# A change to a kernel

A Trainium2 kernel in Tile. Each change is traced through the code before it is run; then its result is given, and at the end why.

## The inputs

From the reference program:

~~~python
D_MODEL = 1024
BATCH = 1
SEQ = 512
DEPTH = 1
N_META = 16
EPS = 1e-6
ATT_HEADS = 8
ATT_HEAD_DIM = 64
ATT_WIDTH = ATT_HEADS * ATT_HEAD_DIM
Q_BLOCK = 128
HGRN_HEADS = 8
HGRN_K = 128
HGRN_V = 128
HGRN_KEY_WIDTH = HGRN_HEADS * HGRN_K
HGRN_WIDTH = HGRN_HEADS * HGRN_V
HGRN_CHUNK = 64
N_GROUPS = 4
EXPERTS_PER_GROUP = 8
N_EXPERTS = N_GROUPS * EXPERTS_PER_GROUP
TOP_K = 2
EXPERT_FF = 512
MOE_BLOCK = 128
IN_SIZES = (ATT_WIDTH, ATT_WIDTH, ATT_WIDTH, ATT_HEADS, HGRN_KEY_WIDTH, HGRN_KEY_WIDTH, HGRN_WIDTH, HGRN_WIDTH, D_MODEL, D_MODEL)
IN_WIDTH = sum(IN_SIZES)
D_FF = 2816
FOURIER_GROUPS = 8
FOURIER_GROUP_DIM = 64
D_FOURIER = FOURIER_GROUPS * FOURIER_GROUP_DIM
D_SCONV = 512
SCONV_WIDTH = 3
DN_HEADS = 4
DN_HEAD_DIM = 128
D_DN = DN_HEADS * DN_HEAD_DIM
DN_CONV_WIDTH = 3
CHUNK = 64
N_BRANCH = 3
PROJ_SIZES = (D_FOURIER, 3 * D_SCONV, 3 * D_DN, D_DN, 2 * DN_HEADS, 2 * DN_HEADS, N_BRANCH * D_MODEL)
_drawn_inputs = setup_inputs
def setup_inputs(seed=0):
    out = dict(first_inputs(seed))
    for name, value in second_inputs(seed + 1).items():
        if name != "x":
            out[name + "_2"] = value
    return out
def setup_inputs(seed=0):
    import zlib
    import numpy as np
    out = dict(_drawn_inputs(seed))
    spreads = {}
    factors = {'hgrn_norm_w': 3.416, 'b_router_group': 6.093, 'b_router_expert': 4.662, 'dn_norm_2': 3.91}
    for name, (base, spread) in spreads.items():
        noise = np.random.default_rng([zlib.crc32(name.encode()), seed]).standard_normal(out[name].shape)
        drawn = base * np.exp(spread * noise) if base else spread * noise
        out[name] = jnp.asarray(drawn.astype(out[name].dtype))
    for name, factor in factors.items():
        out[name] = (out[name] * factor).astype(out[name].dtype)
    return out
~~~

## The kernel

This version passes the check below. Parts that the changes do not touch are left out, as marked.

~~~python
import numpy as np
from contextlib import ExitStack
from itertools import chain
import concourse.bass as bass
import concourse.tile as tile
from concourse import mybir
F32 = mybir.dt.float32
F32R = mybir.dt.float32r
I32 = mybir.dt.int32
U8 = mybir.dt.uint8
BF = mybir.dt.bfloat16
AF = mybir.ActivationFunctionType
OP = mybir.AluOpType
AX = mybir.AxisListType
PSUM = bass.MemoryType.PSUM
P = 128
D = 1024
KT = D // P
NM = 16
S = 512
NT = S // P
T = NM + S
HT = T // 2
EPS = 1e-6
LN_EXP_SET = 6
HEADS = 8
NE = 32
ROWS = 64
OVER = 8
CAP = ROWS
# ... lines 31 to 36 stand in the diff
    VC[_name] = (_n, _w)
    _n += _w
VC_N = _n
VR = {}
_n = 0
for _name, _w in (("br", 36), ("alog", 8), ("dtb", 8), ("nffn", 1024), ("nfinal", 1024), ("g0", 1024)):
    VR[_name] = (_n, _w)
    _n += _w
VR_N = VR["nffn"][0]
def fourier_tables():
    n = np.arange(HT)[None, :]
    tok = np.zeros((P, 2, 5, HT))
    for r in range(2):
        t = 2 * np.arange(HT)[:, None] + r
        a = 2.0 * np.pi * ((t * n) % T) / T
        for j, f in enumerate((np.cos(a), -np.sin(a))):
# ... lines 53 to 58 left out
    for j, f in enumerate((np.cos(a), np.sin(a))):
# ... lines 60 to 62 left out
def shape_constants():
# ... lines 64 to 66 left out
    f = {
        "ident": (p == c),
# ... lines 69 to 72 left out
    fm = {
        "iota": np.broadcast_to(np.arange(256)[None, :], (P, 256)),
        "iotam": np.broadcast_to(np.arange(NE)[None, :] - 64, (P, NE)),
        "g256": np.broadcast_to(4096 - 256 * np.arange(8)[None, :], (P, 8)),
        "slotid": p + 128 * np.arange(NE // 2)[None, :] - 4096,
# ... lines 78 to 87 left out
    for d in (f, fm, fd):
        off, cols, n = {}, [], 0
        for k, v in d.items():
            v = np.asarray(v, np.float32)
            off[k] = (n, v.shape[1])
            cols.append(v)
            n += v.shape[1]
        arrays.append(np.ascontiguousarray(np.concatenate(cols, 1)))
        offs.append(off)
    return arrays, offs
class Builder:
    def __init__(self, nc, tc, io, es, dbg=None):
        self.nc, self.tc, self.io, self.es, self.dbg = nc, tc, io, es, dbg or {}
        self.uid = 0
        self.last_act = None
    def pool(self, name, bufs, es=None, **kw):
        if kw.get("space") is not bass.MemoryType.DRAM:
            kw.setdefault("reuse_waits", "tile")
        return (es or self.es).enter_context(self.tc.tile_pool(name=name, bufs=bufs, **kw))
    def nm(self, s):
        self.uid += 1
        return f"{s}_{self.uid}"
    def t(self, pool, shape, dt=F32, tag=None, name=None):
        n = name or tag
        return pool.tile(list(shape), dt, tag=tag or name, name=self.nm(n))
# ... lines 113 to 119 left out
        self.C = {}
# ... lines 121 to 147 left out
    def constants(self, pool, j):
        src = self.io[f"consts{j}"]
# ... lines 150 to 160 left out
    def pg(self):
        return self.ptile("g", [P, 2, 512])
    def px(self):
        return self.ptile("x", [P, 2, 512])
    def p1(self):
        return self.ptile("s", [P, 512])
# ... lines 167 to 179 left out
    def after(self, i, j):
        self.tc.add_manual_dep(
            i.ins, j.ins.name, mybir.DependencyInfo(mybir.DependencyClass.NoSync, mybir.DependencyReason.DATA), reason="table")
# ... lines 183 to 190 left out
    def slab(self, src, r0, kt, c0, ncol, pool=None, share=False):
# ... lines 192 to 195 left out
        raw = v(wp.tile([P, self.WF], F32, tag="raw", name=self.nm("raw"), bufs=2 if pool else self.raws))
        hi = v(self.t(wp, (P, self.WF), F32R, tag="whi"))
        lo = v(self.t(wp, (P, self.WF), F32R, tag="wlo"))
# ... lines 199 to 210 left out
    def run(steps):
        for _ in steps:
            pass
    def mm3_steps(self, outs, w, kt, c0, m, x, slices, step=2):
        nc = self.nc
        wh, wl = w
# ... lines 217 to 226 left out
    def split(self, hi, lo, src):
        self.nc.scalar.copy(hi, src)
        self.nc.vector.tensor_tensor(lo, src, hi.bitcast(F32), OP.subtract)
    def gemm(self, src, r0, kt, c0, ncols, x, full, evac, slabw=256, big=False):
# ... lines 231 to 236 left out
    def slabs(self, src, r0, kt, c0, ncols):
        wd = min(ncols, self.WF // kt // P * P)
        nxt = self.slab(src, r0, kt, c0, wd)
        for s0 in range(0, ncols, wd):
            w = nxt
            for m in range(0, wd, P):
                if m + P == wd and s0 + wd < ncols:
                    nxt = self.slab(src, r0, kt, c0 + s0 + wd, wd)
                yield w, m, (s0 + m) // P
# ... lines 246 to 262 left out
        nc, tc, io = self.nc, self.tc, self.io
# ... lines 264 to 317 left out
    def interleave(a, b, ratio):
        end = object()
# ... lines 320 to 326 left out
    def mixers(self, es, oes, tiles):
        nc, io, u = self.nc, self.io, self.u
# ... lines 329 to 346 left out
        self.filled, self.hg, self.at, self.late = set(), {}, {}, None
# ... lines 348 to 350 left out
        some = lambda n: [self.gate_item(*g) for _, g in zip(range(n), gates)]
# ... lines 352 to 371 left out
        end = object()
        cores = [hgrn(), att()]
        acc = 0.0
        while cores:
            for c in list(cores):
                if next(c, end) is end:
                    cores.remove(c)
                    if len(cores) == 1:
                        assert self.pairs == 4
                        aes.close()
                        xp = self.gh = self.pool("b1a", 1, oes)
# ... lines 383 to 391 left out
    def filler(self, items):
# ... lines 393 to 398 left out
        nxt = load()
        while nxt:
            f, key, w = nxt
            nxt = load()
            yield from f(w)
            self.filled.add(key)
            nxt = nxt or load()
# ... lines 406 to 408 left out
    def gate_item(self, n, m):
        nc = self.nc
        def ev(p):
# ... lines 412 to 419 left out
            def end():
# ... lines 421 to 425 left out
    def flush(self, after=None):
        end, self.late = self.late, None
# ... lines 428 to 435 left out
        def tile(shape, tag, full, ev):
            def f(w):
                x = self.t(self.aw, shape, tag=tag)
                st.append(x)
                return self.tile_steps(w, KT, 0, self.u, full, lambda p: ev(x, p), not full)
            return f
# ... lines 442 to 463 left out
    def att_setup(self, ap_, es):
        nc, io, C, V = self.nc, self.io, self.C, self.V
# ... lines 466 to 469 left out
        with ExitStack() as e2:
# ... lines 471 to 491 left out
            pr, pm = self.p1(), self.p1()
            nc.tensor.transpose(pm[:8, :NM], ct[:NM, 0], C["ident"][:NM, :NM])
            for i in range(NT):
                nc.tensor.transpose(pr[:8, i * P : (i + 1) * P], ct[:, 1 + i], C["ident"])
# ... lines 496 to 523 left out
    def to_token_major(self, pool, p, dst, j):
# ... lines 525 to 527 left out
        pt, pm = self.p1(), self.p1()
        for i in range(NT):
            nc.tensor.transpose(pt[:, i * P : (i + 1) * P], vf[:, NM + i * P : NM + (i + 1) * P], self.C["ident"])
        nc.tensor.transpose(pm[:NM, :P], vf[:, :NM], self.C["ident"])
# ... lines 532 to 534 left out
        nc, C, cd, ct = self.nc, self.C, self.cd, self.ct
# ... lines 536 to 569 left out
                    nc.tensor.transpose(tp[:, b * P : (b + 1) * P], lg[:, NM + b * P : NM + (b + 1) * P], C["ident"])
                tm = tp[:, 384:] if i < 3 else self.p1()[:, :P]
                nc.tensor.transpose(tm[:NM], lg[:, :NM], C["ident"])
# ... lines 573 to 606 left out
    def hgrn_pair(self, wk, j0, q, vt):
        nc, C, V = self.nc, self.C, self.V
# ... lines 609 to 623 left out
        def small(kx, qx, k0, level):
            pp = self.p1()
            pv = pview(pp, 64)
# ... lines 627 to 640 left out
        while w <= 256:
# ... lines 642 to 659 left out
            elif w == 64:
                pp = self.p1()
                pv = pview(pp, w)
# ... lines 663 to 667 left out
            elif w == 128:
# ... lines 669 to 672 left out
                nc.scalar.copy(sc1, pp[:, :].rearrange("p (m b t) -> p m b t", m=2, b=2))
            else:
                for m in (0, 1):
# ... lines 676 to 678 left out
                    nc.scalar.copy(sc2[:, m], pp[:, :].rearrange("p (b t) -> p b t", b=2))
            yield
            if w == 32:
                for r in (0, 64):
                    nc.scalar.copy(scd[r : r + 64, :, :, r : r + 64], scc[r : r + 64])
            for lo, n in (((0, T),) if w <= 8 else ((NM, S),)):
                pL, pR = halves(pre, lo, n, w)
                sL, sR = halves(suf, lo, n, w)
# ... lines 687 to 691 left out
        qk = wk.tile([P, 2, S], F32, tag="qk", name=self.nm("qk"), bufs=2)
        km = self.t(wk, (P, 2, NM), tag="km")
        e = wk.tile([P, 2, S], F32, tag="e", name=self.nm("e"), bufs=2)
# ... lines 695 to 698 left out
        for m in (0, 1):
# ... lines 700 to 702 left out
            nc.scalar.copy(scm, pp[:NM, :])
            po = self.p1()
            vs = slice(m * P, (m + 1) * P)
# ... lines 706 to 711 left out
            e = wk.tile([P, 2, S], F32, tag="e", name=self.nm("e"), bufs=2)
# ... lines 713 to 720 left out
    def block1_out(self, es):
        nc, io = self.nc, self.io
        fm = lambda d: d.rearrange("(k p) t -> p k t", p=P)
        self.dump("o_a", self.oa, fm)
        wk = self.pool("b1ow", 2, es)
        for w, c, m in self.slabs(io["w_hgrn_out"], 0, KT, 0, D):
            ga = self.t(wk, (P, S), tag="g0")
            nc.sync.dma_start(ga, self.gd[1, m * P : (m + 1) * P])
            gb = self.t(wk, (P, S), tag="g2")
            nc.sync.dma_start(gb, self.gd[2, m * P : (m + 1) * P])
            def ev(p):
                nc.vector.tensor_tensor(gb, gb, p, OP.mult)
                nc.vector.tensor_tensor(ga, ga, gb, OP.add)
                self.split(self.mx[0][:, m], self.mx[1][:, m], ga)
            if m == KT - 1:
# ... lines 736 to 750 stand in the diff
        nc, io, h2 = self.nc, self.io, self.h2
        mh, ml = self.mx
        nc.sync.dma_start(h2, io["x"].rearrange("(i p) d -> p i d", p=P))
# ... lines 754 to 760 stand in the diff
                    for c in range(2):
                        nc.tensor.matmul(acc[i][c], xx[:, k, t], ww[:, c * 512 : (c + 1) * 512],
                                         start=k == 0 and n == 0, stop=k == KT - 1 and n == 2)
            if k == 0:
                yield
        for i in range(NT):
            if i < 2:
                nc.vector.tensor_tensor(self.two(h2[:, i]), self.two(h2[:, i]), big[i], OP.add)
            else:
                for c in range(2):
                    x = h2[:, i, c * 512 : (c + 1) * 512]
                    nc.vector.tensor_tensor(x, x, acc[i][c], OP.add)
        self.dump("h2", h2, lambda d: d.rearrange("(i p) d -> p i d", p=P))
    def pow_rstd(self, dst, ss, scale=1.0 / D):
# ... lines 775 to 777 left out
    def first_of(self, eq, idx, t, x, mx, n):
        nc = self.nc
        b3 = lambda a: a.unsqueeze(2).to_broadcast([P, NT, n])
        iota = lambda k: self.C[k][:, :n].unsqueeze(1).to_broadcast([P, NT, n])
        nc.vector.tensor_tensor(eq, x, b3(mx), OP.is_equal)
        nc.vector.scalar_tensor_tensor(t, eq, -64.0, iota("iota"), OP.mult, OP.add)
        nc.vector.tensor_reduce(idx, t, AX.X, OP.min)
        nc.vector.tensor_tensor(eq, iota("iotam"), b3(idx), OP.is_equal)
    def route(self, rp):
        nc, io, C, V = self.nc, self.io, self.C, self.V
# ... lines 788 to 790 left out
        eb = ExitStack()
        bp = self.pool("routeb", 1, eb, side="right")
        nf = self.t(bp, (P, D), name="nffn")
        nc.sync.dma_start(nf, io["vrow"][:, VR_N : VR_N + D])
# ... lines 795 to 797 left out
        trib = self.t(bp, (P, P), BF, name="tribf")
        nc.vector.tensor_copy(trib, C["tri"][:, 7 : 7 + P])
        oneb = self.t(rp, (P, P), BF, name="onebf")
# ... lines 801 to 805 left out
        for i in range(NT):
            pt = self.pg()
            for k in range(KT):
                nc.tensor.transpose(pt[:, k // 4, (k % 4) * P : (k % 4 + 1) * P], h2[:, i, k * P : (k + 1) * P], C["ident"])
            vT = bp.tile([P, 2, 512], F32, tag="vT", name=self.nm("vT"), bufs=2)
            nc.scalar.copy(vT[:, 0], pt[:, 0])
            nc.vector.tensor_copy(vT[:, 1], pt[:, 1])
# ... lines 813 to 815 left out
            sq = bp.tile([P, D], F32, tag="sq", name=self.nm("sq"), bufs=1)
            nc.scalar.activation(sq, h2[:, i], AF.Square, accum_out=ss[:, i : i + 1])
# ... lines 818 to 820 left out
        for i in range(NT):
            v = bp.tile([P, D], F32, tag="v", name=self.nm("v"), bufs=2)
            if i < 2:
                stt(v, h2[:, i], rs[:, i : i + 1], nf, OP.mult, OP.mult)
            else:
                nc.scalar.mul(v, h2[:, i], rs[:, i : i + 1])
# ... lines 827 to 838 left out
        ts(gt, goh, 1.0, 3.0e38, OP.subtract, OP.mult)
        x = self.t(bp, (P, NT, NE), name="x")
# ... lines 841 to 843 left out
        E = self.t(bp, (P, 2, NT, NE), name="E")
        et = self.t(bp, (P, NT, NE), name="et")
# ... lines 846 to 848 left out
        self.first_of(E[:, 0], idx[:, 0], et, x, m[:, 0], NE)
        stt(x, E[:, 0], -3.0e38, x, OP.mult, OP.add)
        red(m[:, 1], x, AX.X, OP.max)
        self.first_of(E[:, 1], idx[:, 1], et, x, m[:, 1], NE)
        M = self.t(rp, (P, NT, NE), BF, name="M")
# ... lines 854 to 856 left out
        for j in range(1, NT):
            nc.tensor.matmul(pp[:, j * NE : P], oneb, M[:, : NT - j].rearrange("p i e -> p (i e)"), start=False, stop=j == NT - 1)
# ... lines 859 to 869 left out
        last = tt(keyg, key0.rearrange("p a b -> p (a b)").unsqueeze(1).to_broadcast([P, 8, 2 * NT]),
           C["g256"].unsqueeze(2).to_broadcast([P, 8, 2 * NT]), OP.add)
        self.key, self.place, self.keyg = key, place, keyg
        eb.close()
        yield
        ge = self.t(rp, (P, NT, 4), name="ge")
        self.after(tt(ge, g, b3(gm, 4), OP.subtract), last)
# ... lines 877 to 880 left out
        ex = self.t(rp, s4, name="ex")
        self.after(tt(ex, m[:, 1], m[:, 0], OP.subtract), last)
# ... lines 883 to 890 left out
        rows = []
        for n, src in enumerate((key0, gates)):
            r = self.t(kp, (P, 2, S), name=f"row{n}")
            for a in range(2):
                pr = self.p1()
                for i in range(NT):
                    nc.tensor.matmul(pr[:, i * P : (i + 1) * P], src[:, a, i : i + 1].to_broadcast([P, P]), C["ident"], start=True, stop=True)
                nc.scalar.copy(r[:, a], pr[:, :])
            rows.append(r)
        self.rows = rows
        pm = self.p1()
        for i in range(NT):
            nc.tensor.matmul(pm[:, :NE], oneb, M[:, i], start=i == 0, stop=i == NT - 1)
        cnt = self.t(rp, (P, 1), name="cnt")
# ... lines 905 to 939 stand in the diff
        more = [x[:, c] for x in (self.pg(), self.pg()) for c in range(2)] if last else []
        for n in range(2 * NT):
            i, c = n % NT, n // NT
# ... lines 943 to 1082 stand in the diff
        y = y[:ROWS].rearrange("p (c d) -> p c d", c=2)
        rd, kk, kr, kb = (b[:, 896 + 8 * n : 904 + 8 * n].rearrange("p (a i) -> p a i", a=2) for n in range(4))
        rr, base = b[:, 928:929], b[:, 929:930]
        with tc.If(count > CAP):
            ts(rd, self.place, float(CAP), None, OP.is_ge)
            for k in range(2, -(-S // CAP)):
                stt(rd, self.place, float(k * CAP), rd, OP.is_ge, OP.add)
            stt(kk, rd, -float(CAP), self.key, OP.mult, OP.add)
            ts(kk, kk, 4096.0, None, OP.add)
            nc.vector.memset(rr, 0.0)
            with tc.For_i(CAP, count, CAP):
                ts(rr, rr, 1.0, None, OP.add)
                ts(kr, rd, rr, None, OP.is_equal)
                stt(kr, kk, 131072.0, kr, OP.add, OP.mult)
                ts(kr, kr, -131072.0, None, OP.add)
                nc.vector.memset(base, 0.0)
                with tc.For_i(0, NE, 1) as e:
                    ts(kb, kr, base, None, OP.subtract)
                    ts(base, base, float(ROWS), None, OP.add)
                    for i in range(NT):
                        io_ = C["iota"][:, :ROWS]
                        ka, kc = (kb[:, n, i : i + 1] for n in range(2))
                        ga, gb = (self.gates[:, n, i : i + 1] for n in range(2))
                        ts(og[:, i], io_, ka, None, OP.is_equal)
                        ts(ow[:, i], og[:, i], ga, None, OP.mult)
                        ts(t, io_, kc, None, OP.is_equal)
                        tt(og[:, i], og[:, i], t, OP.add)
                        stt(ow[:, i], t, gb, ow[:, i], OP.mult, OP.add)
                    for k in range(KT):
                        pt = self.p1()
                        for i in range(NT):
                            for hl in range(2):
                                nc.tensor.matmul(pt[:, :ROWS], self.v[hl][:, i, k * P : (k + 1) * P].bitcast(F32), og[:, i], start=i == 0 and hl == 0, stop=i == NT - 1 and hl == 1)
                        nc.vector.tensor_copy(xT[:, k], pt[:, :ROWS])
                    ph = self.pg()
                    for k in range(KT):
                        nc.sync.dma_start(w, io["w_expert_in"][bass.ds(e, 1), k * P : (k + 1) * P, :].rearrange("o p d -> p (o d)"))
                        for c in range(2):
                            nc.tensor.matmul(ph[:ROWS, c, :], xT[:, k], w[:, c * 512 : (c + 1) * 512], start=k == 0, stop=k == KT - 1)
                    nc.scalar.activation(hu, ph[:ROWS, 0], AF.Silu)
                    tt(hu, hu, ph[:ROWS, 1], OP.mult)
                    pt = self.p1()
                    for k in range(4):
                        nc.tensor.transpose(pt[:, k * ROWS : (k + 1) * ROWS], hu[:, k * P : (k + 1) * P], C["ident"][:ROWS, :ROWS])
                    nc.vector.tensor_copy(hT, pt[:, : 4 * ROWS].rearrange("p (k s) -> p k s", k=4))
                    py = self.pg()
                    for k in range(4):
                        nc.sync.dma_start(w, io["w_expert_out"][bass.ds(e, 1), k * P : (k + 1) * P, :].rearrange("o p d -> p (o d)"))
                        for c in range(2):
                            nc.tensor.matmul(py[:ROWS, c, :], hT[:, k], w[:, c * 512 : (c + 1) * 512], start=k == 0, stop=k == 3)
                    nc.vector.tensor_copy(y, py[:ROWS])
                    pt = self.p1()
                    for i in range(NT):
                        nc.tensor.transpose(pt[:ROWS, i * P : (i + 1) * P], ow[:, i], C["ident"])
                    nc.vector.tensor_copy(oT, pt[:ROWS])
                    for i in range(NT):
                        pa = self.pg()
# ... lines 1140 to 1142 left out
    def enter(self, xt, tp, rs, split):
        nc, h2 = self.nc, self.h2
        ss = self.t(tp, (P, 2, NT), name="css")
        for j in range(0, NT, 2):
            col = lambda a, n, i: a[:, n, i : i + 1]
            sq = lambda x, n, i: nc.scalar.activation(tp.tile([P, D], BF, tag="sq", name=self.nm("sq"), bufs=1), x, AF.Square, accum_out=col(ss, n, i))
            for i in range(j, j + 2):
                q = sq(h2[:, i], 0, i)
                if i == 0:
                    for x in split[0][0]:
                        self.after(q, x)
            for i in range(j, j + 2):
                m = nc.vector.tensor_tensor(xt[:, i], h2[:, i], self.nrow[:, 0], OP.mult)
                if j:
                    self.after(m, last)
                a = self.t(tp, (P, 1), tag="ca")
                nc.vector.tensor_scalar(a, col(ss, 0, i), EPS / D, EPS * EPS, OP.mult, OP.add)
                q = sq(xt[:, i], 1, i)
                nc.vector.tensor_scalar(col(rs, 1, i), col(ss, 1, i), 1.0 / D, a, OP.mult, OP.add)
                r = nc.gpsimd.tensor_tensor(col(rs, 1, i), col(rs, 1, i), self.mhalf[:, :1], OP.pow)
            for i in range(j, j + 2):
                last = nc.vector.scalar_tensor_tensor(h2[:, i], xt[:, i], col(rs, 1, i), self.nrow[:, 1], OP.mult, OP.mult)
            if j == 0:
                for x in split[1][0]:
                    self.after(x, q)
                yield
            for x in split[1][1][j // 2 : j // 2 + 1]:
                self.after(x, r)
        self.pow_rstd(rs[:, 0], ss[:, 0])
    def meta2(self):
        nc = self.nc
        x = self.t(self.cp, (P, KT, NM), name="meta2x")
        es = ExitStack()
# ... lines 1176 to 1187 left out
        es.close()
    def to_features(self, src, i, put):
        pt = self.pg()
        for k in range(KT):
            self.nc.tensor.transpose(pt[:, k // 4, (k % 4) * P : (k % 4 + 1) * P], src[:, k * P : (k + 1) * P], self.C["ident"])
        for a in range(2):
            put(4 * a, pt[:, a].rearrange("p (k t) -> p k t", k=4))
    def enter_steps(self, h, x, xt, rs):
        nc = self.nc
        c = lambda i: slice(NM + i * P, NM + (i + 1) * P)
        for i in range(NT):
            self.to_features(self.h2[:, i], i, lambda k, p: self.split(x[0][:, k : k + 4, c(i)], x[1][:, k : k + 4, c(i)], p))
            if i:
                yield
        for i in range(NT):
            nc.scalar.mul(xt[:, i], xt[:, i], rs[:, 0, i : i + 1])
            self.to_features(xt[:, i], i, lambda k, p: nc.scalar.copy(h[:, k : k + 4, c(i)], p))
            yield
    def vrow(self, name):
        a, w = VR[name]
        return self.vr[:, a : a + w]
    def block1_all(self, h2es):
        nc = self.nc
        with ExitStack() as e2:
            wo = self.proj_residual(self.block1(e2, h2es))
            next(wo)
            self.wes.close()
# ... lines 1215 to 1231 stand in the diff
                    next(routing)
                    with ExitStack() as e5:
                        self.experts(e5, early, routing)
                we.close()
                self.nrow = self.t(self.pool("nrow", 1, h2es, side="right"), (P, 2, D), name="nrow")
                nc.sync.dma_start(self.nrow, self.io["vrow"][:, VR_N + D :].rearrange("p (a d) -> p a d", a=2))
                self.ses = ExitStack()
                self.stream(self.ses, 2048, 2, "right")
                for tag in ("wlo", "whi", "raw"):
                    self.wp.tile([P, self.WF], F32, tag=tag, name=self.nm(tag), bufs=2)
                self.ffn_first(self.io["ffn1_wi_2"])
    def block2(self):
        nc, V, io = self.nc, self.V, self.io
# ... lines 1245 to 1247 left out
        with ExitStack() as es:
            self.hd = self.t(self.pool("b2d", 1, es, space=bass.MemoryType.DRAM), (D, S), name="hd")
            xp = self.pool("b2x", 1, es)
            x = (self.t(xp, (P, KT, T), F32R, name="x2h"), self.t(xp, (P, KT, T), F32R, name="x2l"))
            self.u2 = x
            fes, res = ExitStack(), ExitStack()
            hes, ses = ExitStack(), self.ses
# ... lines 1255 to 1257 left out
            xt = acc.rearrange("p k t -> p (k t)")[:, : NT * D].rearrange("p (i d) -> p i d", i=NT)
            with ExitStack() as e2:
# ... lines 1260 to 1262 left out
                next(enter)
                nc.sync.dma_start(h[:, :, :NM], io["m2T"].rearrange("(k p) t -> p k t", p=P))
                self.split(x[0][:, :, :NM], x[1][:, :, :NM], self.meta)
                pre = self.enter_steps(h, x, xt, rs)
                next(pre)
                self.run(enter)
# ... lines 1269 to 1271 left out
            first = []
            uf = lambda j: lambda: first.append(self.slab(io["w_in_2"], 0, KT, 256 * j, 256, share=True))
            spill = lambda half, a, b: nc.sync.dma_start(fm(self.hd)[:, :, max(a - NM, 0) : b - NM], h[:, :, max(a, NM) : b])
            ch = [self.norm_chain(h, acc, T, j, gh[:, 8:16], g(2), x, spill) for j in range(2)]
            step = lambda c: lambda: next(c, None)
            self.weave(gemm, [(3, step(ch[0])), (9, uf(0)), (14, step(ch[0])), (15, uf(1))])
            fes.close()
            def leave():
                self.dump("hb1", h, fm)
                res.close()
                hes.close()
                ses.close()
                self.release_h2()
                self.h = self.merged = self.t(self.pool("b2r", 1, es, side="right"), (P, KT, S), name="hres")
            gemm, acc = self.mixer2(res, ses, ch[1], first, leave)
            xp = self.pool("b2z", 1, es)
            x3 = (self.t(xp, (P, KT, S), F32R, name="x3h"), self.t(xp, (P, KT, S), F32R, name="x3l"))
            h = self.h
            ch = [self.norm_chain(h, acc, S, j, g(3), g(4), x3, None) for j in range(2)]
            self.first = []
            fw = lambda c: lambda: self.first.append(self.slab(io["ffn2_wi_2"], 0, KT, c, 256, share=True))
# ... lines 1293 to 1322 left out
        for _ in steps:
# ... lines 1324 to 1326 left out
        for _, f in calls:
# ... lines 1328 to 1390 left out
        self.first, parts = [], []
# ... lines 1392 to 1395 left out
    def ffn(self, es, n, x, H, acc, wi, wo, pre):
        nc = self.nc
        tp = self.pool("fft", 2, es)
        def finish(i, sa, su, view, half):
            a, b = self.cols(n, half)[0][0], self.cols(n, half)[-1][1]
            nc.vector.tensor_tensor(view(sa), view(sa), su, OP.mult)
            self.split(H[0][:, i, a:b], H[1][:, i, a:b], sa[:, a:b])
        def unit(i, w, half=None, ahead=None):
            if half is None:
                for m in (0, 1):
                    sa = self.t(tp, (P, n), tag="sa")
                    def ev(p, view):
                        self.last_fn = nc.scalar.activation(view(sa), p, AF.Silu)
                    yield from self.prod(w[1], KT, m * P, x, n, half, ev)
                    if m and ahead:
                        ahead()
                    yield from self.prod(w[0], KT, m * P, x, n, half, lambda p, view: finish(i + m, sa, p, view, half))
            else:
                su = [self.t(tp, (P, n), tag="su") for _ in range(2)]
                for m in (0, 1):
                    yield from self.prod(w[0], KT, m * P, x, n, half, lambda p, view: nc.scalar.copy(view(su[m]), p))
                for m in (0, 1):
                    sa = self.t(tp, (P, n), tag="sa")
                    def ev(p, view):
                        nc.scalar.activation(view(sa), p, AF.Silu)
                        finish(i + m, sa, view(su[m]), view, half)
                    yield from self.prod(w[1], KT, m * P, x, n, half, ev)
# ... lines 1423 to 1428 left out
        for part, nf in enumerate(parts):
            end = part == len(parts) - 1
            gate = None
            for s0 in range(0, nf, 2):
                c0 = (f0 + s0) * P
                nxt = []
# ... lines 1435 to 1442 left out
            def tile(w, k, half=None):
                def ev(p, view):
                    a = acc[:, k]
                    if part == 0:
                        nc.scalar.copy(view(a), p)
                    else:
                        nc.vector.tensor_tensor(view(a), view(a), p, OP.add)
                    if end:
                        self.square_sum(a, n, k, half)
                return self.prod(w, nf, k % 2 * P, H, n, half, ev)
            ws = []
            nxt = gate
            for k in range(0, KT, 2):
# ... lines 1456 to 1460 left out
                if k + 2 < KT:
                    nxt = self.slab(wo, f0 * P, nf, (k + 2) * P, 256)
# ... lines 1463 to 1471 left out
    def mixer2(self, res, ses, pre, first, leave):
        nc, io = self.nc, self.io
        fm = lambda d: d.rearrange("(k p) t -> p k t", p=P)
        m = [a[:, :, :S] for a in self.u2]
        with ExitStack() as es:
# ... lines 1477 to 1486 left out
            def tile(w, k, half=None):
                def ev(p, view):
                    nc.scalar.copy(view(acc[:, k]), p)
                    self.square_sum(acc[:, k], S, k, half)
                return self.prod(w, KT, k % 2 * P, m, S, half, ev)
            ws = []
# ... lines 1493 to 1507 left out
        nc, io = self.nc, self.io
# ... lines 1509 to 1523 left out
        nc, io = self.nc, self.io
# ... lines 1525 to 1541 left out
    def fourier(self, pre, first, leave):
        nc, io, C = self.nc, self.io, self.C
        with ExitStack() as es:
            uf = self.t(self.pool("fou", 1, es), (P, 4, 2, HT), name="uf")
            def tile(j, half):
                (a, b), = self.cols(T, half)
                def ev(p, view):
                    nc.scalar.copy(uf[:, j, :, a // 2 : b // 2].rearrange("p r t -> p t r"), p.rearrange("p (t r) -> p t r", r=2))
                return self.prod(first[j // 2], KT, j % 2 * P, self.u2, T, half, ev)
# ... lines 1551 to 1558 left out
            xp = self.pool("fo", 1, es)
# ... lines 1560 to 1598 left out
            last = None
            for j in range(4):
# ... lines 1601 to 1604 left out
                last = a
# ... lines 1606 to 1613 left out
    def sconv(self):
        nc, io, V = self.nc, self.io, self.V
        two = self.two
        with ExitStack() as es:
            xp = self.pool("sc", 1, es)
# ... lines 1619 to 1642 left out
    def few_rows(self, pool, w, n, x):
        nc, C = self.nc, self.C
        wp = self.t(pool, (P, KT, n), name="fww")
        nc.sync.dma_start(wp, w.rearrange("(k p) c -> p k c", p=P))
        ws = self.t(pool, (P, KT, 2 * n), F32R, name="fwh")
        self.split(ws[:, :, :n], ws[:, :, n:], wp)
        sel = self.t(pool, (P, n), name="fsel")
        nc.vector.tensor_tensor(sel, C["ident"][:, :n], C["ident"][:, n : 2 * n], OP.add)
# ... lines 1651 to 1658 left out
        pt = self.p1()
# ... lines 1660 to 1668 left out
    def dn_scalars(self, kp, dp):
        nc, io, C, R = self.nc, self.io, self.C, self.R2
        with ExitStack() as e2:
# ... lines 1672 to 1691 left out
            pv = v(pc[:, :40])
# ... lines 1693 to 1717 left out
            pr = self.pg()
            rows = self.t(fp, (8, 5, P), name="gcr")
# ... lines 1720 to 1722 left out
                nc.tensor.transpose(pr[:8, i // 4, (i % 4) * P : (i % 4) * P + n], gc[:n, i], C["ident"][:n, :n])
# ... lines 1724 to 1730 left out
    def delta_net(self, es, pre, first, leave):
        nc, io, C, V = self.nc, self.io, self.C, self.V
# ... lines 1733 to 1775 left out
        def features():
            pend, last = [], None
            for part in (2, 1, 0):
                for w, mo, j in self.slabs(io["w_in_2"], 0, KT, 2048 + part * 512, 512):
# ... lines 1780 to 1785 left out
                    pend = []
# ... lines 1787 to 1794 left out
                    last = nc.scalar.activation(dst, dst, AF.Silu)
# ... lines 1796 to 1816 left out
        xp = self.pool("dno", 1, es)
        y = (self.t(xp, (P, H, S), F32R, name="ydh"), self.t(xp, (P, H, S), F32R, name="ydl"))
        with ExitStack() as e2:
# ... lines 1820 to 1823 left out
            for j in range(H):
                sqs.append(tp.tile([P, S], F32, tag="osq", name=self.nm("osq"), bufs=4))
# ... lines 1826 to 1844 left out
    def dn_transpose(self, x, dst, j):
        nc, C = self.nc, self.C
        pm, pt = self.p1(), self.p1()
        nc.tensor.transpose(pm[:NM, :P], x[:, :NM], C["ident"])
        for i in range(NT):
            nc.tensor.transpose(pt[:, i * P : (i + 1) * P], x[:, NM + i * P : NM + (i + 1) * P], C["ident"])
        nc.vector.tensor_copy(dst[:NM, 0, j * P : (j + 1) * P], pm[:NM, :P])
        nc.scalar.copy(dst[:, 1:, j * P : (j + 1) * P], pt[:, :].rearrange("p (a b) -> p a b", a=4))
    def dn_core(self, es):
# ... lines 1854 to 1861 left out
        for i in range(NT):
            last = i == NT - 1
            a, b = self.dn_batch(1 + i, 0, last), self.dn_batch(NT - i, 1, last)
            end = object()
            while (next(a, end) is not end) + (next(b, end) is not end):
                yield
    def dn_inverse(self, U, n, d):
        nc, C, w_ = self.nc, self.C, self.dw
# ... lines 1870 to 1900 left out
        for l in range(1, nl):
# ... lines 1902 to 1909 left out
            py = v2(self.p1())
# ... lines 1911 to 1929 left out
        py = v1(self.p1())
# ... lines 1931 to 1935 left out
    def dn_batch(self, c, d, last=False):
        nc, C, tc = self.nc, self.C, self.tc
# ... lines 1938 to 1980 left out
        pv = self.p1()
# ... lines 1982 to 2060 left out
def build(nc, tc, io, dbg=None, stop=99):
# ... lines 2062 to 2078 left out
    arrays, io = {}, {"const_off": off}
# ... lines 2080 to 2082 left out
        io[name] = nc.dram_tensor(f"in_{name}_dram", a.shape, mybir.dt.from_np(a.dtype), kind="ExternalInput").ap()
# ... lines 2084 to 2088 left out
~~~

## The check

Each version is built for the chip and then run in the instruction-level simulator with its race detector on. The run must end, and the outputs must be finite and agree with the reference within bounds. A version can fail by a data race, a semaphore race, a deadlock, NaN or inf, wrong values, a read of memory that it has not written, or a refusal by the build. The simulator fills memory that was never written with NaN and refuses most reads of bytes that still belong to an earlier tile. Tile gives a tile its slot at its first write; tiles of one tag take their slots in the order in which the code first writes them, while other ready work may be reordered; a deadlock over slots is found when the kernel is built.

## Change 1, to the kernel above

~~~diff
--- before.py
+++ after.py
@@ -31,6 +31,7 @@
 HL = 4
 EARLY = 7
 RAWS = 10
+RAWS2 = 12
 VC = {}
 _n = 0
 for _name, _w in (("nmix", 8), ("lb", 16), ("hnorm", 1), ("fb", 8), ("gains", 48), ("sconv", 12), ("dnconv", 36), ("dnorm", 1), ("nffn", 8)):
@@ -736,15 +737,21 @@
                 first = self.slab(io["w_o"], 0, 1, 0, D)
             self.tile_mm(w, KT, c, self.oh, False, ev)
         return first
-    def expert_slab(self, src, pool=None, share=False):
-        raw = self.raw_slab(src, pool)
+    def split_slab(self, src):
+        raw = self.t(self.mr, (P, D), tag="raw")
+        self.nc.sync.dma_start(raw, src)
         hi = self.mw.tile([P, D], F32R, tag="whi", name=self.nm("whi"), bufs=HL)
         lo = self.mw.tile([P, D], F32R, tag="wlo", name=self.nm("wlo"), bufs=HL)
-        self.hi_copy = self.nc.scalar.copy(hi, raw)
-        self.lo_sub = (self.nc.gpsimd if share else self.nc.vector).tensor_tensor(lo, raw, hi.bitcast(F32), OP.subtract)
+        self.split(hi, lo, raw)
         return hi, lo
-    def raw_slab(self, src, pool=None):
-        raw = (pool or self.mr).tile([P, D], F32, tag="raw", name=self.nm("raw"), bufs=EARLY if pool else RAWS)
+    def raw_tile(self):
+        n, self.nraw = self.nraw, self.nraw + 1
+        early = 9 <= n < 9 + EARLY
+        m = (n if n < 9 else n - EARLY) % (RAWS + RAWS2)
+        pool = self.early if early else self.mr if m < RAWS else self.mr2
+        return self.t(pool, (P, D), tag="raw")
+    def raw_slab(self, src):
+        raw = self.raw_tile()
         self.nc.sync.dma_start(raw, src)
         return raw
     def proj_residual(self, first):
@@ -754,7 +761,7 @@
         big = [self.pg() for _ in range(2)]
         acc = [[x[:, c] for c in range(2)] for x in big] + [[self.p1() for c in range(2)] for _ in range(2)]
         for k in range(KT):
-            wh, wl = self.expert_slab(io["w_o"][k * P : (k + 1) * P]) if k else [a[:, 0] for a in first]
+            wh, wl = self.split_slab(io["w_o"][k * P : (k + 1) * P]) if k else [a[:, 0] for a in first]
             for i in range(NT):
                 t = slice(i * P, (i + 1) * P)
                 for n, (xx, ww) in enumerate(((mh, wh), (mh, wl), (ml, wh))):
@@ -905,35 +912,22 @@
         red(cnt, pm[:, :NE], AX.X, OP.max)
         self.maxcount = self.t(kp, (P, 1), I32, name="maxcount")
         nc.vector.tensor_copy(self.maxcount, cnt)
-    def gather(self, xp, G, dve=False):
+    def gather(self, xp, G):
         nc, C = self.nc, self.C
         og = xp.tile([P, NT, 256], F32R, tag="og", name=self.nm("og"), bufs=1)
         for i in range(NT):
             a, b = (self.keyg[:, G, n * NT + i : n * NT + i + 1] for n in range(2))
             o = og[:, i]
-            if G > 1:
-                t = xp.tile([P, 256], F32, tag="ot", name=self.nm("ot"), bufs=1)
-                nc.gpsimd.tensor_scalar(o, C["iota"][:, :256], a, None, OP.is_equal)
-                nc.gpsimd.tensor_scalar(t, C["iota"][:, :256], b, None, OP.is_equal)
-                nc.gpsimd.tensor_tensor(o, o.bitcast(F32), t, OP.add)
-            else:
-                nc.vector.tensor_scalar(o, C["iota"][:, :256], a, None, OP.is_equal)
-                nc.vector.scalar_tensor_tensor(o, C["iota"][:, :256], b, o.bitcast(F32), OP.is_equal, OP.add)
-        sx = [xp.tile([P, KT, 2, 2, 64], F32R, tag="sx", name=self.nm("sx"), bufs=3) for _ in range(2)]
+            nc.vector.tensor_scalar(o, C["iota"][:, :256], a, None, OP.is_equal)
+            nc.vector.scalar_tensor_tensor(o, C["iota"][:, :256], b, o.bitcast(F32), OP.is_equal, OP.add)
+        sx = xp.tile([P, KT, 256], F32, tag="sx", name=self.nm("sx"), bufs=1)
         yield sx
         for k in range(KT):
-            p = self.p1()
+            p = self.p1()[:, :256]
             for hl in range(2):
                 for i in range(NT):
-                    nc.tensor.matmul(p[:, hl * 256 : hl * 256 + 256], self.v[hl][:, i, k * P : (k + 1) * P], og[:, i], start=i == 0, stop=i == NT - 1)
-            pv = p[:, :].rearrange("p (a j e s) -> p j e a s", a=2, j=2, e=2)
-            for j in range(2):
-                if j and not G:
-                    nc.vector.tensor_copy(sx[j][:, k], pv[:, j])
-                else:
-                    c = nc.scalar.copy(sx[j][:, k], pv[:, j])
-                    if G:
-                        self.after(c, self.hi_copy)
+                    nc.tensor.matmul(p, self.v[hl][:, i, k * P : (k + 1) * P], og[:, i], start=hl == 0 and i == 0, stop=hl == 1 and i == NT - 1)
+            (nc.vector.tensor_copy if k % 2 else nc.scalar.copy)(sx[:, k], p)
             yield
     def scatter(self, ys, last=False):
         nc, h2 = self.nc, self.h2
@@ -943,140 +937,105 @@
             p = more.pop(0) if last and 2 <= n < 6 else self.p1()
             for a, (os_, y) in enumerate(ys):
                 for hl in range(2):
-                    m = nc.tensor.matmul(p, os_[:, i * P : (i + 1) * P], y[c][:, hl], start=a == 0 and hl == 0, stop=a == len(ys) - 1 and hl == 1)
-                    if last:
-                        self.after(m, self.last_product)
+                    nc.tensor.matmul(p, os_[:, i * P : (i + 1) * P], y[c][:, hl], start=a == 0 and hl == 0, stop=a == len(ys) - 1 and hl == 1)
             x = h2[:, i, c * 512 : (c + 1) * 512]
-            c = nc.vector.tensor_tensor(x, x, p, OP.add)
-            if not last:
-                self.after(c, self.lo_sub)
+            nc.vector.tensor_tensor(x, x, p, OP.add)
             yield
     def experts(self, es, early, routing):
         nc, io, C = self.nc, self.io, self.C
         xp = self.pool("ex", 2, es, side="right")
-        self.units = []
-        def unit():
-            while self.units and next(self.units[0], self) is self:
-                self.units.pop(0)
-        def finish(yp, pr, hu, routing=None):
-            last = pr == NE // 2 - 1
+        self.nraw = 0
+        def side_by_side(out, x, ws, c, k, n):
+            for e in range(2):
+                o = slice(64 * e, 64 * e + 64)
+                nc.tensor.matmul(out[o], x[:, o], ws[e][:, c * 512 : (c + 1) * 512], start=k == 0, stop=k == n - 1)
+        def slabs(src, pr, k):
+            return [self.raw_slab(io[src][2 * pr + e][k * P : (k + 1) * P]) for e in range(2)]
+        def one_hot(pr):
+            os_ = yp.tile([P, S], F32R, tag="os", name=self.nm("os"), bufs=3)
+            sid = C["slotid"][:, pr : pr + 1]
+            kr, gr = self.rows
+            t = yp.tile([P, S], F32, tag="ost", name=self.nm("ost"), bufs=1)
+            nc.gpsimd.tensor_scalar(os_, kr[:, 0], sid, None, OP.is_equal)
+            nc.gpsimd.tensor_scalar(t, kr[:, 1], sid, None, OP.is_equal)
+            nc.gpsimd.tensor_tensor(os_, os_.bitcast(F32), t, OP.add)
+            gs = self.t(yp, (P, 1), tag="gs")
+            junk = yp.tile([P, 2, S], BF, tag="junk", name=self.nm("junk"), bufs=1)
+            nc.vector.scalar_tensor_tensor(junk, kr, sid, gr, OP.is_equal, OP.mult, accum_out=gs)
+            return os_, gs
+        def hidden_features(hu):
             pt = self.p1()
             for k in range(4):
-                nc.tensor.transpose(pt[:, k * P : (k + 1) * P], hu[:, 0, k * P : (k + 1) * P], C["ident"])
+                nc.tensor.transpose(pt[:, k * P : (k + 1) * P], hu[:, k * P : (k + 1) * P], C["ident"])
             hT = self.t(yp, (P, 4, P), tag="hT")
             nc.scalar.copy(hT, pt[:, :].rearrange("p (k s) -> p k s", k=4))
+            return hT
+        def gated(py, gs):
+            t = yp.tile([P, 2, 512], F32R, tag="y", name=self.nm("y"), bufs=4)
+            nc.scalar.mul(t[:, 0], py, gs)
+            nc.vector.scalar_tensor_tensor(t[:, 1], py, gs, t[:, 0].bitcast(F32), OP.mult, OP.subtract)
+            return t
+        def second(pr, hT, os_, gs):
             py = self.pg()
-            py = [py[:, 0], self.pg()[:, 0] if last else py[:, 1]]
-            w = []
-            def product(k, c):
-                for e in range(2):
-                    o = slice(64 * e, 64 * e + 64)
-                    self.last_product = nc.tensor.matmul(py[c][o], hT[:, k, o], w[2 * k + e][:, c * 512 : (c + 1) * 512], start=k == 0, stop=k == 3)
             for k in range(4):
-                for e in range(2):
-                    w.append(self.raw_slab(io["w_expert_out"][pr * 2 + e][k * P : (k + 1) * P]))
-                    if e == 0:
-                        yield
-                product(k, 0)
-                if not last:
-                    product(k, 1)
-                if k == 1:
-                    if routing:
-                        self.run(routing)
-                    os_ = yp.tile([P, S], F32R, tag="os", name=self.nm("os"), bufs=3)
-                    sid = C["slotid"][:, pr : pr + 1]
-                    kr, gr = self.rows
-                    t = yp.tile([P, S], F32, tag="ost", name=self.nm("ost"), bufs=1)
-                    nc.gpsimd.tensor_scalar(os_, kr[:, 0], sid, None, OP.is_equal)
-                    nc.gpsimd.tensor_scalar(t, kr[:, 1], sid, None, OP.is_equal)
-                    nc.gpsimd.tensor_tensor(os_, os_.bitcast(F32), t, OP.add)
-                    gs = self.t(yp, (P, 1), tag="gs")
-                    junk = yp.tile([P, 2, S], BF, tag="junk", name=self.nm("junk"), bufs=1)
-                    nc.vector.scalar_tensor_tensor(junk, kr, sid, gr, OP.is_equal, OP.mult, accum_out=gs)
-                if k < 3:
-                    yield
-            y = []
-            for c in range(2):
-                if last and c:
-                    for k in range(4):
-                        product(k, 1)
-                t = yp.tile([P, 2, 512], F32R, tag="y", name=self.nm("y"), bufs=4)
-                nc.scalar.mul(t[:, 0], py[c], gs)
-                nc.vector.scalar_tensor_tensor(t[:, 1], py[c], gs, t[:, 0].bitcast(F32), OP.mult, OP.subtract)
-                y.append(t)
-            done.append((os_, y))
-            yield
+                ws = slabs("w_expert_out", pr, k)
+                for c in range(2):
+                    side_by_side(py[:, c], hT[:, k], ws, c, k, 4)
+            return os_, [gated(py[:, c], gs) for c in range(2)]
         self.banks(3, 0, 2)
         nxt = self.gather(xp, 0)
         sx = next(nxt)
-        next(nxt)
-        next(nxt)
-        self.units.append(nxt)
-        done, end = [], None
-        slabs = (
-            self.expert_slab(io["w_expert_in"][x][k * P : (k + 1) * P], self.early if x == 1 and k >= KT - EARLY else None, x < 2 and k % 3 == 2)
-            for x in range(NE) for k in range(KT)
-        )
-        nxt_slab = next(slabs)
+        self.run(nxt)
+        done, pend = [], None
         for pr in range(NE // 2):
-            if pr % 2 == 1 and pr < NE // 2 - 1:
-                nxt = self.gather(xp, pr // 2 + 1)
-                sx2 = next(nxt)
-                self.units.append(nxt)
-            elif pr % 2 == 0 and pr:
-                sx = sx2
-                self.units.append(self.scatter(done))
-                done = []
-            hu = self.t(xp, (P, 2, 512), tag="hu")
-            lot = xp.tile([P, 2, 512], F32, tag="lot", name=self.nm("lot"), bufs=1)
-            for e in range(2):
-                ph = self.pg()
-                for k in range(KT):
-                    w = nxt_slab
-                    nxt_slab = next(slabs, None)
-                    x = sx[pr % 2][:, k, e].rearrange("p a s -> p (a s)")
-                    for n, ww in enumerate(w):
-                        for c in range(2):
-                            nc.tensor.matmul(ph[:, c, :], x, ww[:, c * 512 : (c + 1) * 512], start=k == 0 and n == 0, stop=k == KT - 1 and n == 1)
-                    if pr == NE // 2 - 1:
-                        if e * KT + k in range(1, 9):
-                            next(end)
-                        if e * KT + k == 8:
-                            self.units.append(self.scatter(done))
-                            done = []
-                        if k % 2:
-                            unit()
-                    elif k % 2 and end is not None:
-                        next(end)
-                    elif pr == 0 or k % 2 == 0:
-                        unit()
-                a, b = slice(64 * e, 64 * e + 64), slice(64 - 64 * e, 128 - 64 * e)
+            last = pr == NE // 2 - 1
+            ph = self.pg()
+            for k in range(KT):
+                if k == 2 and pend:
+                    done.append(second(*pend))
+                ws = slabs("w_expert_in", pr, k)
                 for c in range(2):
-                    nc.scalar.copy(lot[a, c], ph[b, c])
-                    nc.vector.tensor_tensor(hu[a, c], ph[a, c], lot[a, c], OP.add)
-            while self.units and pr < NE // 2 - 1:
-                unit()
+                    side_by_side(ph[:, c], sx[:, k, pr % 2 * P : pr % 2 * P + P], ws, c, k, KT)
             if pr == 0:
                 early.close()
                 yp = self.pool("exy", 2, es)
                 for tag, w, bufs in (("y", 1024, 4), ("os", S, 3), ("hT", S, 2), ("gs", 1, 2), ("ost", S, 1), ("junk", S, 1)):
                     yp.tile([P, w], F32, tag=tag, name=self.nm(tag), bufs=bufs)
-            nc.scalar.activation(hu[:, 0], hu[:, 0], AF.Silu)
-            nc.vector.tensor_tensor(hu[:, 0], hu[:, 0], hu[:, 1], OP.mult)
-            end = finish(yp, pr, hu, routing if pr == 0 else None)
+                self.run(routing)
+            hu = self.t(xp, (P, 512), tag="hu")
+            nc.scalar.activation(hu, ph[:, 0], AF.Silu)
+            nc.vector.tensor_tensor(hu, hu, ph[:, 1], OP.mult)
+            if last:
+                units = self.scatter(done)
+                done = []
+            elif pr % 2:
+                units = self.gather(xp, pr // 2 + 1)
+                sx = next(units)
+            else:
+                units = self.scatter(done) if pr else iter(())
+                done = []
+            for _ in range(3):
+                next(units, None)
+            hT = hidden_features(hu)
+            pend = (pr, hT) + one_hot(pr)
+            self.run(units)
             if pr == OVER:
                 self.overflow()
-        while self.units:
-            unit()
-        self.run(end)
-        self.run(self.scatter(done, True))
+        pr, hT, os_, gs = pend
+        ws = [slabs("w_expert_out", pr, k) for k in range(4)]
+        y = []
+        for c in range(2):
+            py = self.pg()[:, 0]
+            for k in range(4):
+                side_by_side(py, hT[:, k], ws[k], c, k, 4)
+            y.append(gated(py, gs))
+        self.run(self.scatter([(os_, y)], True))
         self.banks(2, 0, 4)
     def overflow(self):
         nc, tc, io, C = self.nc, self.tc, self.io, self.C
         tt, ts, stt = nc.vector.tensor_tensor, nc.vector.tensor_scalar, nc.vector.scalar_tensor_tensor
         count = nc.values_load(self.maxcount[0:1, 0:1], min_val=0, max_val=S)
-        a, b = (self.mw.tile([P, D], F32, tag="whi", name=self.nm(f"ov{n}"), bufs=HL) for n in "ab")
-        w, y = (self.mw.tile([P, D], F32, tag="wlo", name=self.nm(f"ov{n}"), bufs=HL) for n in "wy")
+        a, b, w, y = (self.raw_tile() for _ in range(4))
         og, ow = (a[:, n * 256 : n * 256 + 256].rearrange("p (i r) -> p i r", i=NT) for n in range(2))
         xT, oT = a[:, 512:].rearrange("p (k r) -> p k r", k=KT), a[:ROWS, 512:]
         hu, hT, t = b[:ROWS, :512], b[:, 512:768].rearrange("p (k r) -> p k r", k=4), b[:, 768 : 768 + ROWS]
@@ -1215,17 +1174,19 @@
             with ExitStack() as e3:
                 vp = self.pool("moev", 1, e3)
                 self.keep = self.pool("keep", 1, e3)
-                we = ExitStack()
-                self.mw = self.pool("moew", 1, we)
-                self.mr = self.pool("moer", 1, we)
+                we, ws = ExitStack(), ExitStack()
+                self.mr = self.pool("moer", RAWS, we)
+                self.mw = self.pool("moew", 1, ws)
                 self.run(wo)
                 e2.close()
                 self.constants(vp, 1)
                 self.vr = self.t(vp, (P, VR_N), name="vrow")
                 nc.sync.dma_start(self.vr, self.io["vrow"][:, :VR_N])
                 self.v = (self.t(vp, (P, NT, D), F32R, name="vh"), self.t(vp, (P, NT, D), F32R, name="vl"))
+                ws.close()
+                self.mr2 = self.pool("moer2", RAWS2, we)
                 early = ExitStack()
-                self.early = self.pool("early", 1, early)
+                self.early = self.pool("early", EARLY, early)
                 with ExitStack() as e4:
                     rp = self.pool("route", 1, e4, side="right")
                     routing = self.route(rp)
~~~

### Trace

1. Diff, in order.
- `RAWS2 = 12` is added.
- `expert_slab` becomes `split_slab`: its raw tile is in `self.mr`, and `whi`/`wlo` stay in `self.mw`.
- `raw_tile` picks among the pools `mr`, `early` and `mr2` by the counter `nraw`.
- `proj_residual` calls `split_slab`.
- `gather` keeps `og`, now always on VectorE. `sx` becomes one F32 tile [P, 8, 256], bufs=1, and hi and lo sum in one bank `p1()[:, :256]`.
- `scatter` loses its `after` edges.
- `experts` is rewritten: F32 weights are used raw, two experts sit side by side in PSUM partitions 0-63 and 64-127, and `second` runs one pair late.
- `overflow` takes four raw tiles instead of `whi`/`wlo`.
- `block1_all`: `moew` gets its own stack `ws`, closed before `moer2` opens; the pool defaults become RAWS, RAWS2 and EARLY.

2. `raw_tile`, by hand. n=0..8 give m=0..8, pool `mr`. n=9..15 satisfy `9 <= n < 9 + EARLY`: seven tiles in `early`, which has 7 slots. n=16 gives m=9, `mr`. n=17..28 give m=10..21, `mr2`, twelve tiles in 12 slots. n=29 gives m=22 % 22 = 0, `mr`. So `mr` gets 10 per turn and `mr2` gets 12, the same as their bufs. `self.t` passes no bufs, so the pool defaults hold, and the diff sets them.

3. Can a tile of `early` be used after `early.close()`? Pair 0 takes `slabs("w_expert_in", 0, k)` for eight k, two each: n=0..15. `pend` is None, so `second` takes nothing. All seven early tiles are written and read before the close, and `yp` takes the space under tile-tracked reuse. Closed.

4. Pool stacking. `moer`, then `moew`, open on one side. `ws.close()` follows `self.run(wo)`, the last user of `whi`/`wlo`; between them only `vp` tiles are made, in a pool opened earlier. Then `moer2` and `early` open. Closing goes `early`, later `moer2` before `moer` inside `we`. The seven raw tiles of `split_slab` (k=1..7) rotate in `mr` before n=0. Order is last-in first-out.

5. Space. Tiles of [P, D] F32 are 4 KiB. Before: 10 + 8 (`whi`, `wlo`) + 7 = 25 tiles, 100 KiB. After: 10 + 12 + 7 = 29, 116 KiB, so +16 KiB. `xp` shrinks: `sx` 24 to 8, `lot` 4 to 0, `hu` 8 to 4, `ot` 1 to 0, so -25 KiB. The expert phase is about 9 KiB smaller. In the routing phase `xp` is not open, and 16 KiB more stands beside `routeb`, whose printed tiles come to roughly 26 KiB, against about 41 KiB of the old `xp`. 26 + 16 = 42 is near the old expert peak of 41 plus 2 for `yp` over `early`. Lines of `route` are left out, so the total cannot be formed; this stays a small doubt.

6. Does `sx` hold the columns the products read? `og` matches `C["iota"][:, :256]`, so column s of 256 is slot s of four experts; the old view `"p (a j e s)"` had j, e, s as 128, 64, 1. New read: `sx[:, k, pr % 2 * P : ...]` then `x[:, o]` with o at 64·e. For pr=1, e=1: columns 192..255, the same slots as j=1, e=1. G for pr=1 is 1, covering pairs 2 and 3; for pr=13 it is 7, covering 14 and 15; pr=15 takes the `last` arm first. Right.

7. The hi/lo sum: start at `hl == 0 and i == 0`, stop at hl=1, i=3, eight matmuls on one address range of one tile. The sum in F32 is v. One group per bank, so no bits of another group are cleared.

8. `sx` with one slot: at odd pr the rebinding follows the k loop, so every reader of the old `sx` is already traced when `sx[:, 0]` is first written. Pair 1 reads the half left from G=0 before that. `og`'s old readers, the previous gather, are complete too. No cycle: the copy waits only for earlier matmuls.

9. `side_by_side`: `out[o]` for e=0 writes quadrants 0 and 1, for e=1 quadrants 2 and 3, in the same bank, both with start at k=0. Does the second start destroy the first? The Trainium skill's page "PSUM — Partial Sum Buffer" has a start matmul clear bits only in the bank and the quadrants it writes, and groups in different quadrants independent. Both operands are F32 and each output is 512 wide, one bank. Closed.

10. The k loop with `second` at k=2: `ph` is open in one `g` tile and `py` takes another; `banks(3, 0, 2)` gives three. `py` is read by `gated` at once in program order. The last pair: two `self.pg()` for py, then two for `more`; the fourth waits for a `py` that `gated` has already read. No circle.

11. Rotation of `os` (3), `y` (4), `hT` and `gs` (2). pr=0 makes os0; pr=1 appends pair 0 and makes os1; pr=2 appends pair 1, opens `scatter([0, 1])` and makes os2; the scatter is run out. pr=3 makes `y` for pair 2 and then os3, both on freed slots. pr=14 scatters 12 and 13; pr=15 appends 14 and scatters `[14]`; the tail scatters 15. Sixteen pairs, each once. `hT` and `gs` of pr are read at k=2 of pr+1, before their successors.

12. New names before first read: `yp` is assigned in pr=0 before `one_hot`; `self.rows` is set by `self.run(routing)` just above it; `gs` comes from `accum_out`. `gated` reads PSUM once per VectorE instruction. GpSimd in `one_hot` touches only SBUF. The tail writes its 8 raw tiles before reading them, and 8 consecutive n fit in the two pools.

13. `overflow` at pr=8: four `raw_tile` calls, F32 [P, D] as before. They keep their slots until the If ends, and `nraw` advances by 4, so the rotation stays whole. The views lie within 1024 columns.

14. Removed `after` edges carried NoSync order for scheduling, and the data dependencies remain. `hi_copy`, `lo_sub`, `last_product` and `units` have no other printed reader.

15. Weighing: addresses, start flags, slots and lifetimes close. The riskiest new access is the pair of starts in one bank, closed by `o = slice(64 * e, 64 * e + 64)`. What remains is the space while routing. A pass is expected.

Verdict before the run: it passes the check (chance of passing: 83 in 100).

### Result

The version passed the check. It also gave the right result on a Trainium2 chip.

## Why change 1 passed

A near version deadlocked:

~~~text
DeadlockException: Deadlock detected!
Tile og_1172_6815 (needed by I-6816, InstTensorScalarPtr from kernel.py::921) is waiting for a slot of tag 'og' of pool 'ex' (bufs=1); all of that tag's slots are held by og_1084_6433.
Tile raw_1024_6227 (needed by I-6228, InstDMACopy from kernel.py::755) is waiting for a slot of tag 'raw' of pool 'early' (bufs=1); all of that tag's slots are held by raw_1023_6225.
[cut]
~~~

From that version to this one:

~~~diff
--- before.py
+++ after.py
@@ -1187,5 +1187,5 @@
                 self.mr2 = self.pool("moer2", RAWS2, we)
                 early = ExitStack()
-                self.early = self.pool("early", 1, early)
+                self.early = self.pool("early", EARLY, early)
                 with ExitStack() as e4:
                     rp = self.pool("route", 1, e4, side="right")
~~~

The riskiest place is the slot count behind the raw weight tiles. `raw_tile` ends in `return self.t(pool, (P, D), tag="raw")`, and `t` passes no `bufs`, so each pool's own default counts (a rule of the code). The test `9 <= n < 9 + EARLY` with `EARLY = 7` sends seven tiles, n=9..15, to `early`. `self.pool("early", EARLY, early)` gives them seven slots, so none waits for another. `moer` and `moer2` likewise get `RAWS` and `RAWS2`.

The near version differs only in that count: 1. Its message says `raw_1024_6227` waits for a slot of tag 'raw' of pool 'early' (bufs=1), held by `raw_1023_6225`. The numbers 6225, 6227 and I-6228 leave room for only one instruction between the two tiles, the DMA of the first, and no product; so they are the two tiles of one `slabs` call, likely n=10 and n=11 (k=5 of pair 0). The second can be written only after the first is released, that is after the c=1, e=0 product of that k; in the written order the c=0, e=1 product, which reads the second tile, stands before it. A wait for `og` opens the report, with `og_1084_6433` as holder. The links between the two are cut, and why the scheduler did not place the c=1, e=0 product first is not shown.

With seven slots the wait in `early` is absent. The next `og` still uses one slot, and it builds. This version also ran correctly on the chip.

The trace in hindsight. The forecast was right. Step 2 decided it: "`self.t` passes no bufs, so the pool defaults hold, and the diff sets them", with seven tiles in seven slots; those are the slots the near version lacked. It did not say what a smaller count would do. Step 5 could not form the routing total because lines of `route` are left out; the pass settles that the space fits. Step 10 took `banks(3, 0, 2)` to give three `g` tiles, and the body of `banks` is left out; the result shows no circle there.

To carry over. When a tile's `bufs` argument is dropped in favour of the pool's default, check that default at every pool the helper can pick against the number of tiles it sends there.
